# A change to a kernel

A Trainium2 kernel in raw Bass. Each change is traced through the code before it is run; then its result is given, and at the end why.

## The inputs

From the reference program:

~~~python
D_MODEL = 1024
BATCH = 1
SEQ = 256
DEPTH = 2
HEAD_DIM = 64
A_HEADS = 8
A_KV_HEADS = 2
A_GROUP = A_HEADS // A_KV_HEADS
A_WINDOW = 128
A_BLOCK = 128
A_BAND_BLOCKS = 3
B_HEADS = 8
GRID_W = 64
B_MAX_ROWS = 8
B_WIN_C = 16
B_QBLOCK_C = 16
B_KBAND_C = 32
FFN_HIDDEN = -(-8 * D_MODEL // (3 * 256)) * 256
ROPE_THETA = 10000.0
EPS = 1e-6
NEG = -1e30
A_Q_W = A_HEADS * HEAD_DIM
A_KV_W = A_KV_HEADS * HEAD_DIM
B_W = B_HEADS * HEAD_DIM
IN_WIDTHS = [A_Q_W, A_KV_W, A_KV_W, B_W, B_W, B_W, D_MODEL, D_MODEL]
IN_COLS = sum(IN_WIDTHS)
IN_SPLITS = np.cumsum(IN_WIDTHS)[:-1].tolist()
N_HEADS_A = 8
HEAD_DIM_A = 64
D_A = N_HEADS_A * HEAD_DIM_A
ATTN_PATTERNS = ((128, 1), (512, 4), (2048, 16))
ATTN_BLOCK = 128
NUM_BUCKETS = 32
MAX_DISTANCE = 2048
N_HEADS_M = 4
HEAD_DIM_M = 128
D_M = N_HEADS_M * HEAD_DIM_M
CONV_K = 4
MLSTM_CHUNK = 128
P_IN = 3 * D_A + 2 * D_M
D_FF = 2816
N_EXPERTS = 8
TOP_K = 2
D_FF_E = 3584
N_DENSE = (DEPTH + 1) // 2
N_MOE = DEPTH // 2
def setup_inputs(seed=0):
    out = dict(first_inputs(seed))
    for name, value in second_inputs(seed + 1).items():
        if name != "x":
            out[name + "_2"] = value
    return out
def setup_inputs(seed=0):
    import zlib
    import numpy as np
    out = dict(_drawn_inputs(seed))
    spreads = {}
    factors = {'attn_norm_g': 7.415,
     'q_norm_a': 8.0,
     'k_norm_a': 8.0,
     'sink_a': 8.0,
     'q_norm_b': 8.0,
     'k_norm_b': 8.0,
     'rel_bias_b': 2.836,
     'rel_bias_2': 3.507,
     'b_gate_2': 8.0,
     'conv_b_2': 8.0,
     'm_norm_g_2': 25.453,
     'router_b_2': 8.0}
    for name, (base, spread) in spreads.items():
        noise = np.random.default_rng([zlib.crc32(name.encode()), seed]).standard_normal(out[name].shape)
        drawn = base * np.exp(spread * noise) if base else spread * noise
        out[name] = __import__('jax').numpy.asarray(drawn.astype(out[name].dtype))
    for name, factor in factors.items():
        out[name] = (out[name] * factor).astype(out[name].dtype)
    return out
~~~

## The kernel

This version passes the check below. Parts that the changes do not touch are left out, as marked.

~~~python
import concourse.bass as bass
from concourse import mybir
from contextlib import ExitStack
import math
import numpy as np
NEG = -1e30
EPS = 1e-6
LN_EPS = 1e-5
ALPHA = 4.0 ** 0.25
NRAW = 3
NSET = 3
SLOT = 2048
# ... lines 13 to 112 left out
    def mark(self, *key):
        self.n += self.step
        self.value[key] = self.n
        return self.sem, self.step
    def at(self, *key):
        return self.sem, self.value[key] if self.counted else self.value.get(key, 0)
# ... lines 119 to 123 left out
        self.number, self.at, self.uses, self.emptied = {}, 0, [0] * 8, []
    def again(self):
        self.at, self.uses = 0, [0] * 8
# ... lines 127 to 154 left out
    def wait_ge(self, sem, value):
        return self
# ... lines 157 to 159 left out
    def wait_ge(self, sem, value):
        if self.passed.get(id(sem), 0) < value:
            self.passed[id(sem)] = value
            self.q.wait_ge(sem, value)
# ... lines 164 to 181 left out
        self.source, at = [], 0
# ... lines 183 to 194 left out
        self.place, self.before, self.turn = [], [], []
# ... lines 196 to 211 left out
def program(nc, x_d, pos_d, ws_d, vec_d, row_d, ln_d, rel_d, relb_d, rw_d, cst_d, one_d, lnc_d, out_d):
# ... lines 213 to 215 left out
    AX = mybir.AxisListType
# ... lines 217 to 219 left out
    with ctx:
# ... lines 221 to 227 left out
        X = sb("X", 2048)
        h_at = (nc.sbuf_base + 31) // 32 * 32
        HH, HL = sb("HH", 2048, f32r), sb("HL", 2048, f32r)
# ... lines 231 to 244 left out
        def at(name, offset, n, dt=f32):
            assert offset + n <= 22016
            return nc.alloc_sbuf_tensor_at(name, [128, n], dt, offset=arena_at + 4 * offset)
        U = at("U", 0, 7168)
        GT = at("GT", 7168, 4096)
        LB = [at("L0", 11264, 2048), at("L1", 13312, 2048)]
        PT = at("PT", 15360, 2048)
# ... lines 252 to 286 left out
        both = [(n + str(t), c) for t in range(2) for n, c in
                (("ss", 2), ("ms", 1), ("rs", 1), ("st", 12), ("ag", 2), ("ve", 1), ("rv", 1))]
        sm = shelf(0, both + [("F", 2)])
        sm.update(shelf(48, [(n + a + str(t), c) for t in range(2) for a, h in (("a", 10), ("b", 16))
                             for n, c in (("hss", h), ("hms", h), ("hrs", h))]
                        + [(n + a + str(t), 8) for t in range(2) for a in "ab" for n in ("mx", "nm", "su", "es", "rz")]))
        sm.update(shelf(48, [(n + "c" + str(t), 8) for t in range(2) for n in ("mx", "nm", "su", "rz")]
# ... lines 294 to 299 left out
        XV = X[:, :].rearrange("p (t n) -> p t n", t=2)
        HV = tuple(h[:, :].rearrange("p (k n) -> p k n", k=8) for h in (HH, HL))
# ... lines 302 to 305 left out
        bias_at = arena_at + 4 * 22016
        OA = [[v[:, :].rearrange("p (k n) -> p k n", k=4) for v in pair] for pair in (
# ... lines 308 to 314 stand in the diff
        flipped = CST[:, C_JJ:C_JJ + 128]
        KD = LB[0]
# ... lines 317 to 320 left out
        IFT = PT[:, 1024:1280]
# ... lines 322 to 328 left out
        def signal(name, step=1):
            signals.append(Signal(ctx.enter_context(nc.semaphore("s_" + name)), step))
            return signals[-1]
        landed = {n: ctx.enter_context(nc.semaphore("s_" + n)) for n in raws}
        x_in, cst_in, small_in = [signal(f"x{t}_in", 16) for t in range(2)], signal("cst_in", 16), signal("small_in", 16)
        ident_in, zeroed = signal("ident_in", 16), signal("zeroed")
        g_first, g_in, ln_in, bias_in = signal("g_first", 16), signal("g_in", 16), signal("ln_in", 16), signal("bias_in", 16)
        rel_in, masked = signal("rel_in", 16), signal("masked")
        scr_out, final_out = signal("scr_out", 16), signal("final_out", 16)
        hi, lo, used = signal("hi"), signal("lo"), signal("used")
        part = signal("part")
        square, mean, root, normed = signal("square"), signal("mean"), signal("root"), signal("normed")
        power = signal("power")
        scaled = signal("scaled")
        angle, trig, turns, gain = signal("angle"), signal("trig"), signal("turns"), signal("gain")
        hsquare, hsum, hmean, hroot, hnormed = (signal(n) for n in ("hsquare", "hsum", "hmean", "hroot", "hnormed"))
        cosine, sine, roped = signal("cosine"), signal("sine"), signal("roped")
        table = signal("table")
        top, raised, sinks_in, sink_exp, evened = (signal(n) for n in ("top", "raised", "sinks_in", "sink_exp", "evened"))
        merged, mixed = signal("merged"), signal("mixed")
        conved, tanhed, xc = signal("conved"), signal("tanhed"), signal("xc")
        zed, forget, forget_exp, decay, inputs, forgets = (
            signal(n) for n in ("zed", "forget", "forget_exp", "decay", "inputs", "forgets"))
        guard_in, guard, weighed, quotient, ostat, oroot, onorm, turned = (
            signal(n) for n in ("guard_in", "guard", "weighed", "quotient", "ostat", "oroot", "onorm", "turned"))
        step, last_step = signal("step"), signal("last_step")
        router_split, gap, gap_exp, gate_done, chosen, tokens_in = (
            signal(n) for n in ("router_split", "gap", "gap_exp", "gate_done", "chosen", "tokens_in"))
        flag, select, selr, yhi, ydone = (signal(n) for n in ("flag", "select", "selr", "yhi", "ydone"))
# ... lines 358 to 362 left out
        T, A, V, G, S = (Engine(q) for q in (nc.tensor, nc.scalar, nc.vector, nc.gpsimd, nc.sync))
# ... lines 364 to 373 left out
        def t_turn_x(b, t):
            src = LB[0][:, 1024 * t:1024 * t + 1024] if b < 4 else XV[:, t, :]
            T.wait_ge(*ident_in.at())
            for c4 in range(2):
# ... lines 378 to 382 left out
                for c in range(4):
                    a = 512 * c4 + 128 * c
                    ins = T.q.transpose(room[:, 128 * c:128 * c + 128], src[:, a:a + 128], ident)
# ... lines 386 to 394 left out
        def t_first_products(s, b, n, keys, between, third):
            def ready(k, t):
                return out("h", b, t, k // 4)
            for t in range(2):
                room = groups.take(T, *keys[t])
                ins = t_rows(room, s, t, HV, ready, n, 0, 4)
                if t == 1:
                    ins.then_inc(*used.mark(s))
                t_rows(room, s + 1, t, HV, ready, n, 4, 4).then_inc(*groups.fill(*keys[t]))
# ... lines 404 to 408 left out
        def t_tokens(s, lhs, ready, n, keys):
            step_k = 8 if n <= 256 else 4
            rooms = {}
            for i, k0 in enumerate(range(0, 8, step_k)):
                for t, key in enumerate(keys):
# ... lines 414 to 418 left out
                    elif t == len(keys) - 1:
                        ins.then_inc(*used.mark(s + i))
                t_free(s + i, full(*keys[-1]) if k0 + step_k == 8 else used.at(s + i))
        def t_features(s, kt, cols, width, sides, keys):
            w = weights(s, kt, cols, width)
            for side, key in zip(sides, keys):
                room = groups.take(T, *key)
                for j, (a, c, rhs, ready) in enumerate(side):
# ... lines 427 to 434 left out
        def t_gate(l, j, parts=(0, 1)):
# ... lines 436 to 438 left out
            for a in parts:
                for k in range(8):
# ... lines 441 to 443 left out
                    ins = t_mm3(room[:, 256 * a:256 * a + 256], [v[:, k, a, :] for v in w],
                                [v[:, k, :] for v in HV], k == 0, k == 7)
# ... lines 446 to 448 left out
        def t_mix(l):
            def ready_a(k):
# ... lines 451 to 462 stand in the diff
                        t_weights(s, k)
                        for mark in ready(k):
# ... lines 465 to 470 left out
        def t_down(s, src, ready, kts, name, i, tiles, after_first=None, tail=None, between=()):
            rooms = {}
            def rows(t, s_, k, k0, halves=(0, 1)):
                w = weights(s_, 2, 1, 1024)
                for h in halves:
# ... lines 476 to 479 left out
                    ins = t_mm3(rooms[t, h][:, :], [v[:, k, 128 * t:128 * t + 128] for v in src],
# ... lines 481 to 522 left out
        def t_swiglu(s, lhs, ready, chunks, tiles, i, between=(), first=None):
# ... lines 524 to 533 left out
            for c, (c0, c1) in enumerate(chunks):
                n = c1 - c0
                if first and c == 0:
# ... lines 537 to 544 left out
                    for t in range(2):
                        t_rows(rooms[t], s + 3, t, HV, ready, n, 4, 4).then_inc(*groups.fill("gu", i, 0, t))
# ... lines 547 to 584 left out
        def t_outputs(l, a, t, kts, v, ready, backwards=False):
            room = groups.take(T, "to", l, a, t)
            for c in range(4):
                for i in range(kts):
                    T.wait_ge(*ready(i))
                    for p in range(2):
                        n = (2 * c + p) * kts + i
                        T.wait_ge(*out("pt", l, a, t, n // 4))
                        weights_t = PT[:, 128 * n:128 * n + 128]
# ... lines 594 to 605 left out
        def t_fold(l, name, n, src, ready, backwards=False):
            if backwards:
                T.wait_ge(*cst_in.at())
            for c2 in range(n // 256):
                room = groups.take(T, "fold", l, name, c2)
                for c in (2 * c2, 2 * c2 + 1):
                    for t in range(2):
                        for mark in ready(t):
                            T.wait_ge(*mark)
                        a = 256 * (c % 2) + 128 * t
                        dst, cols = room[:, a:a + 128], src(t)[:, 128 * c:128 * c + 128]
                        ins = t_mm(dst, cols, flipped, True, True) if backwards else T.q.transpose(dst, cols, ident)
                ins.then_inc(*groups.fill("fold", l, name, c2))
        def t_flip(l, src, j, n, ready):
            T.wait_ge(*cst_in.at())
            T.wait_ge(*ready)
            for c in range(n // 512):
                room = groups.take(T, "flip", l, c)
                t_mm(room[:, :], j, src[:, 512 * c:512 * c + 512], True, True).then_inc(*groups.fill("flip", l, c))
        def t_normed(l):
            return lambda k, t: out("h", 2 * l, t, k // 4)
        def t_block_one(l):
            s = BASE[l]
            def kva(t, ready):
                room = groups.take(T, "kva", l, t)
                t_rows(room, s + KVA, t, HV, ready, 256, 0, 8).then_inc(*groups.fill("kva", l, t))
            t_first_products(s + QA, 2 * l, 512, [("qa", l, t) for t in range(2)], lambda: t_turn_x(2 * l, 1), kva)
            t_free(s + KVA, full("kva", l, 1))
            if l == 0:
                room = groups.take(T, "table")
                T.wait_ge(*small_in.at())
                t_mm(room[0:8, 0:384], PT[0:32, 384:392], PT[0:32, 0:384], True, True).then_inc(*groups.fill("table"))
            t_tokens(s + QB, HV, t_normed(l), 512, [("qb", l, t) for t in range(2)])
            t_tokens(s + KB, HV, t_normed(l), 512, [("kb", l, t) for t in range(2)])
            t_tokens(s + VB, HV, t_normed(l), 512, [("vb", l, t) for t in range(2)])
            t_fold(l, "qa", 512, lambda t: QAT[t][:, 0:512], lambda t: [roped.at(l, t, 0)])
            t_fold(l, "ka", 256, lambda t: KD[:, 256 * t:256 * t + 256], lambda t: [roped.at(l, t, 2)])
# ... lines 643 to 648 left out
            def ready_a(h):
                return [out("fold", l, "qa", h // 4), out("fold", l, "ka", 0)]
            t_gate(l, 0)
            t_scores(l, "a", 0, q_a, k_a, 256, ready_a)
            t_gate(l, 1)
            t_scores(l, "a", 1, q_a, k_a, 256, ready_a)
            t_gate(l, 2)
            t_fold(l, "qb", 512, lambda t: QBT[t][:, 0:512], lambda t: [hnormed.at(l, "b", t)], True)
            t_fold(l, "kb", 512, lambda t: QBT[t][:, 512:1024], lambda t: [hnormed.at(l, "b", t)])
            def q_b(h, t):
                a = 1536 + 256 * (h // 2) + 128 * t
                return QT[64 * (h % 2):64 * (h % 2) + 64, a:a + 128]
            def k_b(h):
                a = 2560 + 256 * (h // 2)
                return QT[64 * (h % 2):64 * (h % 2) + 64, a:a + 256]
            def ready_b(h):
                return [out("fold", l, "qb", h // 4), out("fold", l, "kb", h // 4)]
            def v_a(h, i):
                return QAT[i][:, 640 + 64 * (h // 4):704 + 64 * (h // 4)]
            def v_b(h, i):
                return QBT[i][:, 1024 + 64 * h:1088 + 64 * h]
# ... lines 670 to 674 left out
            t_scores(l, "b", 0, q_b, k_b, 256, ready_b)
# ... lines 676 to 678 left out
            t_scores(l, "b", 1, q_b, k_b, 256, ready_b)
# ... lines 680 to 690 left out
        def t_feed_forward(l, s_hidden, s_down):
            turn = t_swiglu(s_hidden, HV, lambda k, t: out("h", 2 * l + 1, t, k // 4), F_CHUNKS, 2, l,
# ... lines 693 to 695 left out
        def t_block_two(l):
            s = BASE[l]
            def pair(c):
                return [[(0, c_, HV, lambda k: [out("h", 2 * l, t, k // 4) for t in range(2)]) for c_ in range(2)]]
# ... lines 700 to 738 left out
            def heads(name, w, src, ready):
# ... lines 740 to 892 left out
        def t_warm():
            T.wait_ge(*zeroed.at())
            for _ in range(5):
                t_mm(banks[7][:, :], PT[:, 1024:1152], PT[:, 1024:1536], True, True)
# ... lines 897 to 922 left out
        def a_part(dst, src, *key):
            A.wait_ge(*full(*key))
            A.q.activation(dst, src, ACT.Copy, scale=1.0).then_inc(*part.mark(*key))
        def a_turn_x(b, t):
            for c4 in range(2):
                a_part(HV[0][:, 4 * c4:4 * c4 + 4, 128 * t:128 * t + 128],
                       groups.bank("h", b, t, c4)[:, :].rearrange("p (c n) -> p c n", c=4), "h", b, t, c4)
        def a_turn_o(l, a, t, dst):
            a_part(dst[0][:, :, 128 * t:128 * t + 128],
                   groups.bank("to", l, a, t)[:, :].rearrange("p (c n) -> p c n", c=4), "to", l, a, t)
        def a_square(b, t):
            if b < 4:
                for h in range(2):
# ... lines 936 to 939 left out
                    A.q.activation(LB[1][:, 512 * h:512 * h + 512], XV[:, t, 512 * h:512 * h + 512], ACT.Square,
                                   accum_out=sm[f"ss{t}"][:, h:h + 1]).then_inc(*square.mark(b, t, h))
        def a_head_square(l, a, t):
            heads = 10 if a == "a" else 16
            src = QAT[t][:, 0:640] if a == "a" else QBT[t][:, 0:1024]
            for key in (("qa", l, t), ("kva", l, t)) if a == "a" else (("qb", l, t), ("kb", l, t)):
# ... lines 946 to 954 stand in the diff
            if l < 2:
                A.q.activation(GT[:, 512 * j:512 * j + 512], room[:, :], ACT.Tanh,
# ... lines 957 to 963 left out
        def a_exps(l, a, t, n, sinks=False):
            L = LB[t]
            nm, su = sm[f"nm{a}{t}"], sm[f"su{a}{t}"]
            A.wait_ge(*top.at(l, a, t))
            for h in range(8):
                A.q.activation(L[:, 256 * h:256 * h + n], L[:, 256 * h:256 * h + n], ACT.Exp, bias=nm[:, h:h + 1],
                               accum_out=su[:, h:h + 1]).then_inc(*raised.mark(l, a, t, h))
                if sinks and h == 0:
                    es = sm[f"es{a}{t}"]
                    A.wait_ge(*sinks_in.at(l, t))
                    A.q.activation(es, es, ACT.Exp).then_inc(*sink_exp.mark(l, t))
        def a_turn_p(l, a, t, heads, kts):
            for c in range(0, heads * kts // 4, 2):
                if a == "a" and t == 0:
                    A.wait_ge(*hsum.at(l, "b", 1))
                a_copy(PT[:, 512 * c:512 * c + 512], ("pt", l, a, t, c), 512)
# ... lines 980 to 989 left out
        def a_gain_load(b):
# ... lines 991 to 995 left out
            elif b == 2:
# ... lines 997 to 999 left out
            elif b in (5, 6, 7):
# ... lines 1001 to 1065 left out
        def a_block_one(l):
# ... lines 1067 to 1069 left out
            a_copy(QAT[0][:, 0:512], ("qa", l, 0), 512)
            a_copy(QAT[0][:, 512:768], ("kva", l, 0), 256)
            a_hi(s + KVA + 2)
            if l == 0:
# ... lines 1074 to 1078 left out
                A.q.dma_start(scr, PT[0:8, 512:896]).then_inc(*scr_out.mark())
# ... lines 1080 to 1082 left out
            a_copy(QBT[0][:, 0:512], ("qb", l, 0), 512)
# ... lines 1084 to 1087 left out
            a_copy(QBT[0][:, 512:1024], ("kb", l, 0), 512)
            a_hi(s + VB + 2)
            a_hi(s + VB + 3)
            a_copy(QBT[0][:, 1024:1536], ("vb", l, 0), 512)
# ... lines 1092 to 1105 left out
            a_copy(QT[:, 1536:2048], ("fold", l, "qb", 0), 512, BV[2 * l])
            a_copy(QT[:, 2560:3072], ("fold", l, "kb", 0), 512, BV[2 * l + 1])
            a_turn_p(l, "a", 0, 8, 2)
            a_hi(gate_slot(l, 5))
            a_gate(l, 3)
            a_turn_o(l, "a", 0, OA[0])
            a_turn_p(l, "a", 1, 8, 2)
# ... lines 1113 to 1115 left out
            a_turn_o(l, "a", 1, OA[0])
            a_hi(gate_slot(l, 7))
            a_exps(l, "b", 1, 256)
            a_gate(l, 5)
# ... lines 1120 to 1130 stand in the diff
            a_down(s + OUT, 4, 2 * l + 1)
            a_feed_forward(l, s + HID, s + DOWN)
        def a_conv(l, h):
# ... lines 1134 to 1136 left out
        def a_block_two(l):
# ... lines 1138 to 1158 left out
                               scale=0.5).then_inc(*groups.empty("z", l, c))
            a_exps(l, "c", 1, 256)
            a_hi(gate_slot(l, 2))
# ... lines 1162 to 1170 stand in the diff
            a_gate(l, 2)
            a_conv(l, 3)
            a_turn_o(l, "c", 1, OA[1])
# ... lines 1174 to 1181 left out
            A.q.activation(sm["ab"], sm["ab"], ACT.Exp, scale=-1.0).then_inc(*forget_exp.mark(l, 0))
            A.wait_ge(*forget_exp.at(l, 0))
            A.q.activation(sm["lg"], sm["ab"], ACT.Ln, bias=1.0).then_inc(*forget_exp.mark(l, 1))
            a_hi(gate_slot(l, 6))
            a_gate(l, 4)
            for t in range(2):
                n, L = 128 * (t + 1), LB[t]
                A.wait_ge(*top.at(l, "m", t))
                for h in range(4):
                    A.q.activation(L[:, 256 * h:256 * h + n], L[:, 256 * h:256 * h + n], ACT.Exp,
                                   bias=sm[f"nmm{t}"][:, h:h + 1]).then_inc(*raised.mark(l, "m", t, h))
                A.wait_ge(*guard_in.at(l, t))
                A.q.activation(sm[f"gdm{t}"], sm[f"gdm{t}"], ACT.Exp).then_inc(*guard.mark(l, t))
# ... lines 1195 to 1197 left out
            a_turn_p(l, "m", 0, 4, 1)
            a_hi(s + BR)
            a_turn_p(l, "m", 1, 4, 2)
            a_gate(l, 6)
            a_hi(s + BR + 1)
# ... lines 1203 to 1209 stand in the diff
            a_mix(l)
            a_gain_load(2 * l + 1)
            a_down(s + OUT2, 4, 2 * l + 1)
# ... lines 1213 to 1225 left out
        def a_gates():
            for t in range(2):
                A.wait_ge(*gap.at(t))
                A.q.activation(sm[f"d{t}"], sm[f"d{t}"], ACT.Exp).then_inc(*gap_exp.mark(t))
# ... lines 1230 to 1236 left out
        def a_experts(page):
# ... lines 1238 to 1242 left out
            for e in range(8 * page, 8 * page + 8):
# ... lines 1244 to 1248 left out
                elif e % 8 < 7:
# ... lines 1250 to 1296 left out
        def v_rest(dst, src, *key):
            V.wait_ge(*part.at(*key))
            V.q.tensor_tensor(dst[1], src, dst[0].bitcast(f32), ALU.subtract).then_inc(*groups.empty(*key))
# ... lines 1300 to 1303 left out
        def v_turn_o(l, a, t, dst):
            v_rest([d[:, :, 128 * t:128 * t + 128] for d in dst],
                   groups.bank("to", l, a, t)[:, :].rearrange("p (c n) -> p c n", c=4), "to", l, a, t)
        def v_layer_norm(b, t, gb, half):
            st, ag, ve, rs = (sm[f"{n}{t}"] for n in ("st", "ag", "ve", "rv"))
# ... lines 1309 to 1325 left out
        def v_norm(b, t, half):
            if b < 4:
                hv = LB[0][:, 1024 * t:1024 * t + 1024]
                ss, ms = sm[f"ss{t}"], sm[f"ms{t}"]
# ... lines 1330 to 1336 left out
                V.q.tensor_scalar(ms, ss[:, 0:1], 1.0 / 1024, EPS, ALU.mult, ALU.add).then_inc(*step.mark())
                V.wait_ge(*step.now())
                V.wait_ge(*square.at(b, t, 1))
                V.q.scalar_tensor_tensor(ms, ss[:, 1:2], 1.0 / 1024, ms, ALU.mult, ALU.add).then_inc(*mean.mark(b, t))
# ... lines 1341 to 1349 left out
        def v_scale_x(name, l):
# ... lines 1351 to 1360 left out
            V.q.tensor_scalar(X[:, :], X[:, :], ALPHA, None, ALU.mult).then_inc(*scaled.mark(name, l))
# ... lines 1362 to 1428 left out
        def v_rope_tables():
            F, ang = sm["F"], TRIG[:, 0:64]
# ... lines 1431 to 1448 left out
            for j, quarter in enumerate((0.0, 0.25)):
                K = LB[1][:, 64 * j:64 * j + 64]
                R = LB[1][:, 128 + 64 * j:192 + 64 * j]
# ... lines 1452 to 1457 left out
                src = ang
                for c in pieces:
                    V.q.scalar_tensor_tensor(R, K, -c, src, ALU.mult, ALU.add).then_inc(*step.mark())
                    V.wait_ge(*step.now())
                    src = R
# ... lines 1463 to 1465 left out
                V.q.tensor_scalar(R, R, 3.1415925, -3.1415925, ALU.min, ALU.max).then_inc(*angle.mark(j))
        def v_head_sum(l, a, t):
# ... lines 1468 to 1485 stand in the diff
            V.wait_ge(*hnormed.at(l, "a", t))
            V.wait_ge(*turns.at(l, t, 1, 1))
            for w, (h0, h1) in enumerate(((0, 8), (8, 10))):
                n = h1 - h0
                cg = CS[:, 256 * t + 128 * w:256 * t + 128 * w + 64]
                V.q.tensor_tensor(ROOM[t][:, 64 * h0:64 * h1].rearrange("p (h d) -> p h d", h=n),
                                  QAT[t][:, 64 * h0:64 * h1].rearrange("p (h d) -> p h d", h=n),
                                  cg[:, None, :].to_broadcast([128, n, 64]), ALU.mult).then_inc(*cosine.mark(l, t, w))
        def v_rope(l, t):
# ... lines 1495 to 1499 left out
            V.q.tensor_tensor(QAT[t][:, 0:512].rearrange("p (h d) -> p h d", h=8), q1, q2,
# ... lines 1501 to 1505 left out
        def v_scores(l, a, t, n, bias, sinks=None):
            L = LB[t]
            mx, nm = (sm[f"{x}{a}{t}"] for x in ("mx", "nm"))
# ... lines 1509 to 1520 left out
            if sinks is not None:
                V.wait_ge(*top.at(l, a, t))
                V.q.tensor_tensor(sm[f"es{a}{t}"], sinks, nm, ALU.add).then_inc(*sinks_in.mark(l, t))
        def v_even(l, a, t, n):
            su, rz = (sm[f"{x}{a}{t}"] for x in ("su", "rz"))
            for r in range(2):
                own = slice(4 * r, 4 * r + 4)
                P = LB[t][:, 1024 * r:1024 * r + 1024].rearrange("p (h n) -> p h n", h=4)[:, :, 0:n]
                V.wait_ge(*raised.at(l, a, t, 4 * r + 3))
                if a == "a":
                    V.wait_ge(*sink_exp.at(l, t))
                    V.q.tensor_tensor(su[:, own], su[:, own], sm[f"es{a}{t}"][:, own], ALU.add).then_inc(*step.mark())
                    V.wait_ge(*step.now())
                V.q.reciprocal(rz[:, own], su[:, own]).then_inc(*step.mark())
                V.wait_ge(*step.now())
                V.q.tensor_tensor(P, P, rz[:, own][:, :, None].to_broadcast([128, 4, n]),
                                  ALU.mult).then_inc(*evened.mark(l, a, t, r))
        def v_turn_p(l, a, t, heads, kts):
            for c in range(1, heads * kts // 4, 2):
                v_copy(PT[:, 512 * c:512 * c + 512], ("pt", l, a, t, c), 512)
# ... lines 1541 to 1563 left out
        def v_block_one(l):
# ... lines 1565 to 1568 left out
            v_copy(QAT[1][:, 0:512], ("qa", l, 1), 512)
            v_lo(s + KVA + 2)
            v_copy(QAT[1][:, 512:768], ("kva", l, 1), 256)
            if l == 0:
                v_rope_tables()
                V.wait_ge(*full("table"))
                V.q.tensor_tensor(PT[0:8, 512:896], groups.bank("table")[0:8, 0:384], PT[0:8, 512:896],
                                  ALU.add).then_inc(*groups.empty("table"))
            v_lo(s + QB + 2)
            v_lo(s + QB + 3)
            v_copy(QBT[1][:, 0:512], ("qb", l, 1), 512)
            for t in range(2):
# ... lines 1581 to 1587 stand in the diff
            for t in range(2):
                v_rope(l, t)
            v_lo(s + VB + 2)
            v_lo(s + VB + 3)
            v_copy(QBT[1][:, 1024:1536], ("vb", l, 1), 512)
            V.wait_ge(*rel_in.at(l))
            V.wait_ge(*cst_in.at())
            for c in range(6):
                ins = V.q.tensor_tensor(BIAS[:, 512 * c:512 * c + 512].rearrange("p (a k) -> p a k", k=64),
                                        REL[:, :].rearrange("p (a k) -> p a k", k=127)[:, 8 * c:8 * c + 8, 0:64],
                                        CST[:, None, C_MB:C_MB + 64].to_broadcast([128, 8, 64]), ALU.add)
# ... lines 1599 to 1602 left out
            sinks = ROW[:, 256 + 8 * l:264 + 8 * l]
            def bias_a(t):
                return lambda h: CST[:, C_MA + 256 * t:C_MA + 256 * t + 256]
# ... lines 1606 to 1613 stand in the diff
            v_even(l, "a", 0, 256)
            v_gate(l, 2)
            V.wait_ge(*gain.at("qk", 2 * l))
            v_copy(QT[:, 2048:2560], ("fold", l, "qb", 1), 512, BV[2 * l])
            v_copy(QT[:, 3072:3584], ("fold", l, "kb", 1), 512, BV[2 * l + 1])
            v_turn_p(l, "a", 0, 8, 2)
            v_even(l, "a", 1, 256)
            v_gate(l, 3)
            v_turn_o(l, "a", 0, OA[0])
            V.wait_ge(*masked.at(l))
            v_scores(l, "b", 0, 256, bias_b(0))
            v_turn_p(l, "a", 1, 8, 2)
            v_gate(l, 4)
# ... lines 1627 to 1640 stand in the diff
            v_feed_forward(l, s + HID, s + DOWN)
        def v_conv(l, h):
            c, xm = XC[:, 256 * h:256 * h + 256], XM[:, 256 * h:256 * h + 256]
# ... lines 1644 to 1654 left out
        def v_block_two(l):
# ... lines 1656 to 1668 left out
                V.wait_ge(*out("flip", 2, 2))
                V.wait_ge(*out("flip", 2, 3))
            v_scores(l, "c", 0, 128, lambda h: BIAS[:, 256 * h + 128:256 * h + 256])
# ... lines 1672 to 1690 stand in the diff
            v_conv(l, 3)
            v_turn_o(l, "c", 1, OA[1])
            v_scale_x("wo", l)
# ... lines 1694 to 1700 left out
            ab, lg, FLV, FNV = (sm[n].rearrange("p (t n) -> p t n", t=2) for n in ("ab", "lg", "FL", "FN"))
# ... lines 1702 to 1705 left out
            V.q.tensor_tensor(IF, groups.bank("ift", l)[:, 0:16].rearrange("p (t n) -> p t n", t=2),
                              ROW[:, None, 272 + 8 * (l - 2):280 + 8 * (l - 2)].to_broadcast([128, 2, 8]),
# ... lines 1708 to 1717 left out
            for t in range(2):
                n, L = 128 * (t + 1), LB[t]
                mx, nm, gd, nq, rq = (sm[f"{x}m{t}"] for x in ("mx", "nm", "gd", "nq", "rq"))
                for h in range(4):
# ... lines 1722 to 1727 left out
                    elif t == 1 and h % 2:
# ... lines 1729 to 1752 left out
            for t in range(2):
                st, ag, ve, rs = (sm[f"{x}m{t}"] for x in ("st", "ag", "ve", "rv"))
# ... lines 1755 to 1757 left out
                V.q.tensor_tensor(o.rearrange("p (h d) -> p h d", h=4),
                                  groups.bank("pv", l, "m", t)[:, :].rearrange("p (h d) -> p h d", h=4),
                                  sm[f"rqm{t}"][:, :, None].to_broadcast([128, 4, 128]),
# ... lines 1761 to 1772 left out
                if t == 0:
                    v_turn_p(l, "m", 1, 4, 2)
                V.wait_ge(*oroot.at(l, t))
                for h in range(4):
                    ins = V.q.tensor_scalar(o[:, 128 * h:128 * h + 128], o[:, 128 * h:128 * h + 128],
                                            ag[:, 2 * h:2 * h + 1], rs[:, h:h + 1], ALU.subtract, ALU.mult)
# ... lines 1779 to 1787 left out
                        vec("m_g", 4 * (l - 2) + h), ZT[:, 256 * h + 128 * t:256 * h + 128 * t + 128],
                        ALU.mult, ALU.mult)
                ins.then_inc(*groups.empty("to", l, "m", t))
# ... lines 1791 to 1798 stand in the diff
            v_down(s + OUT2, 4, 2 * l + 1, "wo", l, 0.5)
            if l == 2:
                v_feed_forward(l, s + HID2, s + DOWN2)
        def v_chosen(t):
            logit, rank = sm[f"lo{t}"], sm[f"rk{t}"]
# ... lines 1804 to 1809 left out
            other, own = logit[:, None, :].to_broadcast([128, 8, 8]), logit[:, :, None].to_broadcast([128, 8, 8])
# ... lines 1811 to 1818 left out
            V.q.tensor_reduce(rank, more, AX.X, ALU.add).then_inc(*step.mark())
            V.wait_ge(*step.now())
            V.q.tensor_scalar(sm["se"][:, 8 * t:8 * t + 8], rank, 2.0, None, ALU.is_lt).then_inc(*chosen.mark(t))
# ... lines 1822 to 1825 left out
        def v_router():
            iota = CST[:, C_IOTA:C_IOTA + 8]
            V.q.tensor_tensor(EARLIER[:, :].rearrange("p (e j) -> p e j", e=8), iota[:, None, :].to_broadcast([128, 8, 8]),
                              iota[:, :, None].to_broadcast([128, 8, 8]), ALU.is_gt).then_inc(*step.mark())
# ... lines 1830 to 1836 left out
            V.q.tensor_tensor(POS, groups.bank("pos")[:, 0:16], sm["se"], ALU.mult).then_inc(*groups.empty("pos"))
# ... lines 1838 to 1846 left out
        def v_gates():
            se, most = sm["se"], sm["most"]
            for t in range(2):
                logit, d, v1, a1 = (sm[f"{n}{t}"] for n in ("lo", "d", "v1", "a1"))
                V.q.tensor_reduce(v1, logit, AX.X, ALU.max).then_inc(*step.mark())
# ... lines 1852 to 1854 left out
            V.q.tensor_reduce(most, groups.bank("most")[:, 0:8], AX.X, ALU.max).then_inc(*groups.empty("most"))
            V.wait_ge(*out("most"))
            V.q.tensor_scalar(FLAG[:, :], most, 128.0, None, ALU.is_gt).then_inc(*flag.mark())
        def v_gates_end():
            for t in range(2):
                d, a1 = (sm[f"{n}{t}"] for n in ("d", "a1"))
                V.wait_ge(*gap_exp.at(t))
                V.q.tensor_tensor(d, d, sm["se"][:, 8 * t:8 * t + 8], ALU.mult).then_inc(*step.mark())
                V.wait_ge(*step.now())
                V.q.tensor_reduce(a1, d, AX.X, ALU.add).then_inc(*step.mark())
# ... lines 1865 to 1912 left out
        def vector_front():
            V.q.memset(PT[:, 1024:1536], 0.0).then_inc(*zeroed.mark())
# ... lines 1915 to 1937 left out
        def g_power(o, x):
            G.wait_ge(*power.at())
            return G.q.tensor_tensor(o, x, PW[:, 0:x.shape[1]], ALU.pow)
        def g_norm(b):
            for t in range(2):
                G.wait_ge(*mean.at(b, t))
                o, x = ("rs", "ms") if b < 4 else ("rv", "ve")
                g_power(sm[f"{o}{t}"], sm[f"{x}{t}"]).then_inc(*root.mark(b, t))
        def g_turns(l):
            for j in range(2):
                G.wait_ge(*trig.at(j))
            G.wait_ge(*small_in.at())
            for t in range(2):
                for w in range(2):
                    g = ROW[:, 128 * l + 64 * w:128 * l + 64 * w + 64]
                    base = 256 * t + 128 * w
                    for hf in range(2):
                        a = base + 32 * hf
                        G.q.tensor_tensor(CS[:, a:a + 32], TRIG[:, 128 + 32 * t:160 + 32 * t],
                                          g[:, 32 * hf:32 * hf + 32], ALU.mult)
                        a = base + 64 + 32 * hf
                        ins = G.q.tensor_tensor(CS[:, a:a + 32], TRIG[:, 64 + 32 * t:96 + 32 * t],
                                                g[:, 32 - 32 * hf:64 - 32 * hf], ALU.mult)
                        if hf == 0:
                            ins.then_inc(*turns.mark(l, t, w, "sine"))
                            G.wait_ge(*turns.at(l, t, w, "sine"))
                            ins = G.q.tensor_scalar(CS[:, a:a + 32], CS[:, a:a + 32], -1.0, None, ALU.mult)
                        ins.then_inc(*turns.mark(l, t, w, hf))
        def g_head_norm(l, a, t):
            G.wait_ge(*hmean.at(l, a, t))
            g_power(sm[f"hrs{a}{t}"], sm[f"hms{a}{t}"]).then_inc(*hroot.mark(l, a, t))
        def g_sines(l, t):
            if t == 1:
                G.wait_ge(*out("h", 2 * l, 1, 1))
            G.wait_ge(*hnormed.at(l, "a", t))
            G.wait_ge(*turns.at(l, t, 1, 1))
            for w, (h0, h1) in enumerate(((0, 8), (8, 10))):
                n = h1 - h0
                xq = QAT[t][:, 64 * h0:64 * h1].rearrange("p (h d) -> p h d", h=n)
                t2 = ROOM[t][:, 640 + 64 * h0:640 + 64 * h1].rearrange("p (h d) -> p h d", h=n)
                sg = CS[:, 256 * t + 128 * w + 64:256 * t + 128 * w + 128]
                for hf in range(2):
                    G.q.tensor_tensor(t2[:, :, 32 * hf:32 * hf + 32], xq[:, :, 32 - 32 * hf:64 - 32 * hf],
                                      sg[:, None, 32 * hf:32 * hf + 32].to_broadcast([128, n, 32]),
                                      ALU.mult).then_inc(*sine.mark(l, t, w, hf))
        def pool_front():
            g_norm(0)
            G.wait_ge(*small_in.at())
            for i in (0, 2):
                G.q.tensor_scalar(BV[i], BV[i], 0.125, None, ALU.mult).then_inc(*gain.mark("qk", i))
            for l in range(2):
                g_turns(l)
                for t in range(2):
                    g_head_norm(l, "a", t)
                for t in range(2):
# ... lines 1993 to 1998 stand in the diff
            b_gate = VECS[:, VEC["b_gate"]:VEC["b_gate"] + 32]
            G.q.tensor_scalar(b_gate, b_gate, 0.5, None, ALU.mult).then_inc(*gain.mark("gate"))
            for l in (2, 3):
                for t in range(2):
                    G.wait_ge(*ostat.at(l, t))
                    g_power(sm[f"rvm{t}"], sm[f"vem{t}"]).then_inc(*oroot.mark(l, t))
# ... lines 2005 to 2007 left out
        def s_slot(n):
# ... lines 2009 to 2014 left out
            if r.startswith("more"):
                if n < BASE[1] + HID:
                    S.wait_ge(*full("to", 0 if n < BASE[1] + 2 else 1, "b", 1))
                elif n < BASE[2] + 2:
# ... lines 2019 to 2021 left out
            elif r.startswith("once"):
                S.wait_ge(*normed.at(7, 1, 1))
            elif r.startswith("spare"):
# ... lines 2025 to 2028 left out
        def sync_front():
# ... lines 2030 to 2040 left out
            S.q.dma_start(PT[0:32, 0:384], one_d).then_inc(*small_in.mark())
            S.q.dma_start(PT[0:32, 384:392], rel_d).then_inc(*small_in.mark())
            S.q.dma_start(PT[0:8, 512:896], lnc_d).then_inc(*small_in.mark())
# ... lines 2044 to 2096 left out
        before = [dict(e.passed) for e in engines]
# ... lines 2098 to 2146 left out
~~~

## The check

Each version is built for the chip and then run in the instruction-level simulator with its race detector on. The run must end, and the outputs must be finite and agree with the reference within bounds. A version can fail by a data race, a semaphore race, a deadlock, NaN or inf, wrong values, a read of memory that it has not written, or a refusal by the build. The simulator fills memory that was never written with NaN and refuses most reads of bytes that still belong to an earlier tile. The race detector takes semaphore waits and drains, with what follows from them, as order. Queue order serves between TensorE's matmuls and transposes, except in the row-tile case below; on another engine it does not order a compute instruction's write after an earlier compute instruction's read, whatever the distance. It also counts as data races, when nothing orders them, two engines on one PSUM bank and 32-partition quadrant, reads included; two matmuls from different row tiles of one tiling mode into one bank and quadrant; and two Pool instructions in which different Q7 cores both read or both write the same 16 partitions, the cores being counted from each operand's start partition. A wait on an engine's compute instruction covers its earlier compute instructions. Most reads of SBUF or PSUM bytes last written under another tensor's name are refused, padding included.

## Change 1, to the kernel above

~~~diff
--- before.py
+++ after.py
@@ -308,7 +308,9 @@
             (at("OAH0", 4608, 1024, f32r), at("OAL0", 5632, 1024, f32r)),
             (nc.alloc_sbuf_tensor_at("OAH1", [128, 1024], f32r, offset=bias_at + 4 * 2048),
              at("OAL1", 20992, 1024, f32r)))]
-        OB = [v[:, 4:8, :] for v in HV]
+        OB = [[v[:, :].rearrange("p (k n) -> p k n", k=4)
+               for v in (at("OBH", 11264, 1024, f32r), at("OBL", 12288, 1024, f32r))],
+              [v[:, 4:8, :] for v in HV]]
         QAT = [U[:, 768 * t:768 * t + 768] for t in range(2)]
         QBT = [U[:, 1536 + 1536 * t:3072 + 1536 * t] for t in range(2)]
         REL = at("REL", 4608, 48 * 127)
@@ -451,12 +453,12 @@
                 return [out("to", l, "a" if l < 2 else "c", t) for t in range(2)]
             def ready_b(k):
                 return [out("to", l, "b", t) if l < 2 else turned.at(l, t) for t in range(2)]
-            sides = ((0, OA[l // 2], ready_a), (1, OB, ready_b))
+            sides = ((0, OA[l // 2], ready_a), (1, OB[l // 2], ready_b))
             for j in range(4):
                 s = first_slot(l, MIX if l < 2 else BR) + j
                 w = weights(s, 4, 2, 256)
                 rooms = [groups.take(T, "mix", l, j, c) for c in range(2)]
-                order = [(c, side) for side in sides for c in range(2)] if j == 0 else [
+                order = [(c, side) for side in sides for c in range(2)] if j == 0 and l >= 2 else [
                     (c, side) for c in range(2) for side in sides]
                 for c, (a, rhs, ready) in order:
                     for k in range(4):
@@ -946,9 +948,9 @@
                 A.wait_ge(*out(*key))
             if l == 0 and a == "a" and t == 0:
                 A.wait_ge(*scr_out.at())
-            elif t == 1 or a == "b":
-                A.wait_ge(*(hsum.at(l, a, 0) if t == 1 else hsum.at(l, "a", 1)))
-            A.q.activation(PT[:, 0:64 * heads], src, ACT.Square).then_inc(*hsquare.mark(l, a, t))
+            elif a == "b":
+                A.wait_ge(*hsum.at(l, "a", t))
+            A.q.activation(PT[:, 1024 * t:1024 * t + 64 * heads], src, ACT.Square).then_inc(*hsquare.mark(l, a, t))
         def a_gate(l, j):
             room = groups.bank("gate", l, j)
             A.wait_ge(*full("gate", l, j))
@@ -1120,11 +1122,11 @@
             a_turn_p(l, "b", 0, 8, 2)
             a_hi(s + MIX)
             a_turn_p(l, "b", 1, 8, 2)
+            a_turn_o(l, "b", 0, OB[0])
             a_gate(l, 6)
             a_hi(s + MIX + 1)
+            a_turn_o(l, "b", 1, OB[0])
             a_gate(l, 7)
-            for t in range(2):
-                a_turn_o(l, "b", t, OB)
             a_hi(s + MIX + 2)
             a_mix(l)
             a_gain_load(2 * l + 1)
@@ -1162,9 +1164,9 @@
             a_gate(l, 0)
             a_conv(l, 0)
             a_hi(gate_slot(l, 3))
+            a_turn_p(l, "c", 0, 8, 1)
             a_gate(l, 1)
             a_conv(l, 1)
-            a_turn_p(l, "c", 0, 8, 1)
             a_conv(l, 2)
             a_turn_o(l, "c", 0, OA[1])
             a_turn_p(l, "c", 1, 8, 2)
@@ -1203,7 +1205,7 @@
             a_gate(l, 7)
             for t in range(2):
                 A.wait_ge(*out("to", l, "m", t))
-                A.q.activation(OB[0][:, :, 128 * t:128 * t + 128],
+                A.q.activation(OB[1][0][:, :, 128 * t:128 * t + 128],
                                O2[:, 512 * t:512 * t + 512].rearrange("p (c n) -> p c n", c=4), ACT.Copy,
                                scale=1.0).then_inc(*part.mark("om", l, t))
             a_hi(s + BR + 2)
@@ -1468,18 +1470,15 @@
             heads = 10 if a == "a" else 16
             ss, ms = (sm[f"{n}{a}{t}"] for n in ("hss", "hms"))
             V.wait_ge(*hsquare.at(l, a, t))
-            V.q.tensor_reduce(ss, PT[:, 0:64 * heads].rearrange("p (h d) -> p h d", h=heads), AX.X,
+            V.q.tensor_reduce(ss, PT[:, 1024 * t:1024 * t + 64 * heads].rearrange("p (h d) -> p h d", h=heads), AX.X,
                               ALU.add).then_inc(*hsum.mark(l, a, t))
             V.wait_ge(*hsum.at(l, a, t))
             V.q.tensor_scalar(ms, ss, 1.0 / 64, EPS, ALU.mult, ALU.add).then_inc(*hmean.mark(l, a, t))
-        def v_head_norm(l, a, t):
-            heads = 10 if a == "a" else 16
-            view = QAT[t][:, 0:640] if a == "a" else QBT[t][:, 0:1024]
-            rs = sm[f"hrs{a}{t}"]
-            V.wait_ge(*hroot.at(l, a, t))
-            vv = view.rearrange("p (h d) -> p h d", h=heads)
-            V.q.tensor_tensor(vv, vv, rs[:, :, None].to_broadcast([128, heads, 64]),
-                              ALU.mult).then_inc(*hnormed.mark(l, a, t))
+        def v_head_norm(l, t):
+            vv = QAT[t][:, 0:640].rearrange("p (h d) -> p h d", h=10)
+            V.wait_ge(*hroot.at(l, "a", t))
+            V.q.tensor_tensor(vv, vv, sm[f"hrsa{t}"][:, :, None].to_broadcast([128, 10, 64]),
+                              ALU.mult).then_inc(*hnormed.mark(l, "a", t))
         def v_cosines(l, t):
             if t == 1:
                 V.wait_ge(*out("h", 2 * l, 1, 1))
@@ -1581,7 +1580,7 @@
                 v_head_sum(l, "a", t)
             v_lo(s + KB + 2)
             for t in range(2):
-                v_head_norm(l, "a", t)
+                v_head_norm(l, t)
                 v_cosines(l, t)
             v_lo(s + KB + 3)
             v_copy(QBT[1][:, 512:1024], ("kb", l, 1), 512)
@@ -1606,8 +1605,6 @@
             def bias_b(t):
                 return lambda h: BIAS[:, 384 * h + 128 - 128 * t:384 * h + 384 - 128 * t]
             v_scores(l, "a", 0, 256, bias_a(0), sinks)
-            for t in range(2):
-                v_head_norm(l, "b", t)
             v_gate(l, 0)
             v_gate(l, 1)
             v_scores(l, "a", 1, 256, bias_a(1), sinks)
@@ -1627,14 +1624,14 @@
             v_turn_o(l, "a", 1, OA[0])
             v_scores(l, "b", 1, 256, bias_b(1))
             v_even(l, "b", 0, 256)
+            v_even(l, "b", 1, 256)
+            v_turn_p(l, "b", 0, 8, 2)
             v_gate(l, 5)
-            v_turn_p(l, "b", 0, 8, 2)
             v_gate(l, 6)
-            v_even(l, "b", 1, 256)
             v_turn_p(l, "b", 1, 8, 2)
+            v_turn_o(l, "b", 0, OB[0])
             v_gate(l, 7)
-            for t in range(2):
-                v_turn_o(l, "b", t, OB)
+            v_turn_o(l, "b", 1, OB[0])
             v_lo(s + MIX + 2)
             v_mix(l)
             v_down(s + OUT, 4, 2 * l + 1, "wo", l, 0.5)
@@ -1672,19 +1669,19 @@
             v_lo(s + XM2 + 2)
             v_lo(s + XM2 + 3)
             v_copy(XM[:, 512:1024], ("xm", l, 1), 512)
+            v_even(l, "c", 0, 128)
             for c in range(2):
                 v_lo(s + Z2 + c + 2)
                 V.wait_ge(*out("z", l, c))
                 z = ZT[:, 512 * c:512 * c + 512]
                 V.q.tensor_scalar(z, z, 1.0, 0.5, ALU.add, ALU.mult).then_inc(*zed.mark(l, c))
             v_scores(l, "c", 1, 256, lambda h: BIAS[:, 256 * h:256 * h + 256])
-            v_even(l, "c", 0, 128)
+            v_even(l, "c", 1, 256)
             v_gate(l, 0)
             v_conv(l, 0)
+            v_turn_p(l, "c", 0, 8, 1)
             v_gate(l, 1)
-            v_even(l, "c", 1, 256)
             v_conv(l, 1)
-            v_turn_p(l, "c", 0, 8, 1)
             v_conv(l, 2)
             v_turn_o(l, "c", 0, OA[1])
             v_turn_p(l, "c", 1, 8, 2)
@@ -1791,8 +1788,8 @@
             for t in range(2):
                 o = O2[:, 512 * t:512 * t + 512]
                 V.wait_ge(*part.at("om", l, t))
-                V.q.tensor_tensor(OB[1][:, :, 128 * t:128 * t + 128], o.rearrange("p (c n) -> p c n", c=4),
-                                  OB[0][:, :, 128 * t:128 * t + 128].bitcast(f32),
+                V.q.tensor_tensor(OB[1][1][:, :, 128 * t:128 * t + 128], o.rearrange("p (c n) -> p c n", c=4),
+                                  OB[1][0][:, :, 128 * t:128 * t + 128].bitcast(f32),
                                   ALU.subtract).then_inc(*turned.mark(l, t))
             v_lo(s + BR + 2)
             v_mix(l)
@@ -1993,6 +1990,10 @@
                     g_sines(l, t)
                 for t in range(2):
                     g_head_norm(l, "b", t)
+                    G.wait_ge(*hroot.at(l, "b", t))
+                    vv = QBT[t][:, 0:1024].rearrange("p (h d) -> p h d", h=16)
+                    G.q.tensor_tensor(vv, vv, sm[f"hrsb{t}"][:, :, None].to_broadcast([128, 16, 64]),
+                                      ALU.mult).then_inc(*hnormed.mark(l, "b", t))
                 g_norm(2 * l + 1)
                 if l == 0:
                     g_norm(2)
~~~

### Trace

1. The diff, in order.
 - `OB` becomes a pair: new tensors `OBH` (arena words 11264–12287) and `OBL` (12288–13311) for layers 0 and 1, and the old `HV[4:8]` views for layers 2 and 3.
 - `t_mix` takes `OB[l // 2]`, and uses the side-first order only for `l >= 2`.
 - `a_head_square` writes `PT` at `1024 * t`, and its waits change.
 - `a_block_one`, `a_block_two`, `v_block_one` and `v_block_two` move `turn_p`, `turn_o` and `even` calls.
 - The layer 2/3 `OB` references are re-indexed.
 - `v_head_sum` reads `PT` at `1024 * t`.
 - `v_head_norm` handles only "a"; the "b" multiply moves to GpSimd in `pool_front`, with `hnormed.mark(l, "b", t)` there.

2. `OBH`/`OBL` share bytes with `L0` (`"L0", 11264, 2048`), 2048 words exactly. Does ACT overwrite `LB[0]` while it is live? `a_turn_o(l, "b", 0, OB[0])` goes through `a_part`, which waits `full("to", l, "b", 0)`. In `t_outputs` TensorE reaches that fill after `out("pt", l, a, t, n // 4)` for all chunks, so the transposes that read P of tile 0 are done. Tile 1 uses `L1` from 13312, which does not overlap. VectorE writes `OBL` after `part.at`, so it is behind the same fill. The readers in `t_mix` wait `out("to", l, "b", t)` for both tiles, and the names match between writer and reader. The new tensors are f32r in SBUF written by ACT and VectorE, like `OAH0`. This closes on the printed waits.

3. `PT` halves. For "a", t=1 writes columns 1024–1663; for "b", t=0 writes 0–1023 and t=1 writes 1024–2047, the end of the 2048-word tensor.
 - The warm matmuls read `PT[:, 1024:1536]`. ACT at (0, "a", 1) first waits `out("qa", 0, 1)`, a VectorE copy that follows a later TensorE fill, so the warm reads are behind it.
 - For "b", `A.wait_ge(*hsum.at(l, "a", t))` covers the VectorE read of the same half.
 - `a_turn_p` for "a", t=0 still waits `hsum.at(l, "b", 1)`, which on VectorE also covers (b, 0).
 - `v_head_sum` reads the same offset that ACT wrote. This closes.

4. The new Pool multiply: `G.q.tensor_tensor(vv, vv, sm[f"hrsb{t}"]...)`, all SBUF, f32, starting at partition 0, so each core keeps its own 16 partitions. The preceding power op on the same engine writes `hrsb`, and `G.wait_ge(*hroot.at(l, "b", t))` orders it; the Trainium skill's GPSIMD page asks for such a completion wait wherever another core's bytes are read, and here one stands anyway. Is the in-place write of `QBT` ordered after the ACT square that reads it? `hmean(b, t)` follows `hsum`, which follows `hsquare`, so it is. Data order closes.

5. The signal that it marks: which increments make up `hnormed`? There is one object, `signal("hnormed")`, and `mark` reads `self.n += self.step`, `self.value[key] = self.n`, `return self.sem, self.step`. That is one semaphore and one running count, assigned in the order in which the Python code emits marks. Before, VectorE alone marked it, in the run order a0, a1, b0, b1 for layer 0 and then the same for layer 1 (values 1–8). Now VectorE marks `(l, "a", t)` and GpSimd marks `(l, "b", t)`. The counts of two queues are joined by emission order.

6. The emission order of the engines is in left-out lines, so each placement is tried. `pool_front` is one plain function with `for l in range(2)`, so its four b marks come out together with no VectorE marks between them.
 - All VectorE first: a(0,0)=1, a(0,1)=2, a(1,0)=3, a(1,1)=4, b(0,0)=5, b(0,1)=6, b(1,0)=7, b(1,1)=8.
 - GpSimd first: b = 1, 2, 3, 4 and a = 5, 6, 7, 8.
 - GpSimd between the two VectorE blocks: a(0)=1, 2; b = 3, 4, 5, 6; a(1)=7, 8.

7. Run of the first placement. VectorE raises the semaphore to 1 and 2; `v_cosines` and `g_sines` at values 1 and 2 pass. GpSimd finishes b(0,0) and b(0,1), giving 3 and 4. TensorE then reaches `t_fold(l, "qb", 512, ..., lambda t: [hnormed.at(l, "b", t)], True)` and waits for 5. The next increment is a(1,0) in layer 1, by `v_head_norm(1, 0)`, which needs `hroot` of layer 1, hence layer 1's qa products, which TensorE issues after this wait. GpSimd's own next hnormed increment is for layer 1's b and needs the same products. The semaphore stays at 4.

8. Run of the second placement. `v_cosines(0, 0)` waits `hnormed.at(0, "a", 0)` = 5 when only VectorE's own marks, at most 1, have happened; `g_sines(0, 0)` also waits 5, before any b mark. Both queues stop.

9. Run of the third placement. Layer 0 works: 1, 2, then 3, 4, and TensorE's waits at 3 and 4 pass. In layer 1, `v_head_norm(1, 0)` brings the count to 5, and `v_cosines(1, 0)` waits for 7. GpSimd's `g_sines(1, 0)` also waits for 7, and its b marks come after that. It stops as well.

10. Could the count be met early instead, as a semaphore race? In placement one the first unmet wait is above every reachable count, and the waits at 1 and 2 are met only by VectorE's marks, since GpSimd's b marks come behind `g_sines`, which itself waits for them. No early satisfaction appears before the stop.

11. Remaining places. `v_even(l, "b", 1)` now precedes `v_turn_p(l, "b", 0)`: it waits `raised` from `a_exps(l, "b", 1)`, and ACT runs that call before `a_gate(l, 5)` and the tile 0 copies; nothing printed contradicts it. `v_even(l, "c", 1)` follows `v_scores(l, "c", 1)`, with ACT's `a_exps(l, "c", 1, 256)` ahead of its gates. The TensorE order for these lies in left-out lines.

12. Weighed: the OB aliasing and the PT halves close. The shared `hnormed` count stops every printed placement, with VectorE, GpSimd or TensorE waiting on a value that only work behind the wait can produce. The forecast is a deadlock, in layer 0 for the whole-engine emission orders.

Verdict before the run: it deadlocks (chance of passing: 9 in 100).

### Result

The version deadlocked.

~~~text
DeadlockException: Deadlock detected!
simulate(): machine quiescent with 58 timeline(s) still parked — deadlock:
  core 0 I-14179: parked on SemWait { wait: SyncWait { sync_type: semaphore, id: 190, ant_name: Some("s_full5"), wait_mode: sem_ge_imm, wait_value: Some(4), wait_reg: None }, receive_overhead_ns: 8 }
  core 0 I-17493: parked on SemWait { wait: SyncWait { sync_type: semaphore, id: 191, ant_name: Some("s_full6"), wait_mode: sem_ge_imm, wait_value: Some(4), wait_reg: None }, receive_overhead_ns: 7 }
  core 0 I-21636: parked on SemWait { wait: SyncWait { sync_type: semaphore, id: 130, ant_name: Some("s_mean"), wait_mode: sem_ge_imm, wait_value: Some(3), wait_reg: None }, receive_overhead_ns: 35 }
[cut]
~~~

## Trying a fix

Steps 5 to 7 found it; their first placement fits. GpSimd at `s_mean` >= 3 is in `g_norm(1)`, past both layer 0 b marks. `s_full5` and `s_full6` >= 4 are likely the qb folds behind TensorE's cut `hnormed` wait. A repair can give GpSimd's marks their own count.

~~~diff
--- before.py
+++ after.py
@@ -345,4 +345,5 @@
         angle, trig, turns, gain = signal("angle"), signal("trig"), signal("turns"), signal("gain")
         hsquare, hsum, hmean, hroot, hnormed = (signal(n) for n in ("hsquare", "hsum", "hmean", "hroot", "hnormed"))
+        hnormed_b = signal("hnormed_b")
         cosine, sine, roped = signal("cosine"), signal("sine"), signal("roped")
         table = signal("table")
@@ -656,6 +657,6 @@
             t_scores(l, "a", 1, q_a, k_a, 256, ready_a)
             t_gate(l, 2)
-            t_fold(l, "qb", 512, lambda t: QBT[t][:, 0:512], lambda t: [hnormed.at(l, "b", t)], True)
-            t_fold(l, "kb", 512, lambda t: QBT[t][:, 512:1024], lambda t: [hnormed.at(l, "b", t)])
+            t_fold(l, "qb", 512, lambda t: QBT[t][:, 0:512], lambda t: [hnormed_b.at(l, t)], True)
+            t_fold(l, "kb", 512, lambda t: QBT[t][:, 512:1024], lambda t: [hnormed_b.at(l, t)])
             def q_b(h, t):
                 a = 1536 + 256 * (h // 2) + 128 * t
@@ -1994,5 +1995,5 @@
                     vv = QBT[t][:, 0:1024].rearrange("p (h d) -> p h d", h=16)
                     G.q.tensor_tensor(vv, vv, sm[f"hrsb{t}"][:, :, None].to_broadcast([128, 16, 64]),
-                                      ALU.mult).then_inc(*hnormed.mark(l, "b", t))
+                                      ALU.mult).then_inc(*hnormed_b.mark(l, t))
                 g_norm(2 * l + 1)
                 if l == 0:
~~~

VectorE alone now raises `hnormed` through 1 to 4, and GpSimd alone raises `hnormed_b` through 1 to 4, so emission order no longer matters and the qb folds can start. The patch costs one more semaphore. A left-out wait on the old b key, or a bank-order deadlock or race from the moved `turn_p`, `turn_o` and `even` calls, could still show. The printed waits for `OB` and the `PT` halves close, so a pass is likely. Chance of passing: 82 in 100.

The patched version passed the check.

The pass confirms that a count of GpSimd's own lets TensorE's folds start; the patched version was not run on a chip. The patch cures the fault, adds no order beyond what the folds need and keeps the whole change, at the price of one semaphore. The try's link of two parked waits to the qb folds rested on left-out lines, and it said likely. The pass does not prove that link.

## Why change 1 failed

The deciding rule is in the code: `mark` does `self.n += self.step` and stores that count as the value to wait for, so a wait on one mark's value demands as many increments as there are marks emitted up to and including it, whichever queue makes them. It stops for good if one of those it needs can only run behind the wait. Before the change VectorE alone marked `hnormed`, and its one queue kept the two orders the same. A chip would be harmed too: by the same arithmetic the wait is never met (not run).

The trace in hindsight. The forecast of a deadlock was right. Steps 5 and 7 decided it, and they hold. Steps 6 to 9 rested on the left-out emission order, and tried three placements. The `s_mean` wait at 3 points to step 7: in step 8 GpSimd would stop in `g_sines(0, 0)`, and in step 9 it would pass layer 0's `g_norm(1)`.

The patched version keeps the `OB` aliasing, the `PT` halves and the moved `v_even` calls, so the doubts closed in steps 2 and 3 and left partly open in step 11 are settled for the simulator.

To carry over. When an operation that marks a running-count signal moves to another engine, list all marks of that signal in emission order and in run order. If two queues share it, compare the count reachable before each wait with the value that the wait demands. Check also that an increment the wait does not count cannot meet it early: such an increment is safe when it is ordered after the wait or after the increments that the wait counts.
